# A change to a kernel

A Trainium2 kernel in Tile. Each change is traced through the code before it is run; then its result is given, and at the end why.

## The inputs

From the reference program:

~~~python
D_MODEL = 1024
BATCH = 1
SEQ = 256
DEPTH = 2
N_MIXERS = 2
N_CONV_LAYERS = (DEPTH + 1) // 2
N_ATTN_LAYERS = DEPTH // 2
CONV_WIDTH = 3
N_HEADS = 16
HEAD_DIM = D_MODEL // N_HEADS
MOBA_BLOCK = 256
MOBA_TOPK = 3
Q_CHUNK = 64
ROPE_THETA = 10000.0
PEER_HEADS = 8
PEER_NKEYS = 128
PEER_EXPERTS = PEER_NKEYS * PEER_NKEYS
PEER_QDIM = 128
PEER_HALF = PEER_QDIM // 2
PEER_TOPK = 16
PEER_CHUNK = 128
RMS_EPS = 1e-6
kernel_name = "hybrid_shortconv_moba_peer"
_drawn_inputs = setup_inputs
def setup_inputs(seed: int = 0) -> dict:
    key = jax.random.key(seed)
    ks = jax.random.split(key, 16)
    D = D_MODEL
    f32 = jnp.float32
    x = jax.random.normal(ks[0], (BATCH, SEQ, D), f32)
    norm_mix = 1.0 + 0.01 * jax.random.normal(ks[1], (DEPTH, D), f32)
    norm_ffn = 1.0 + 0.01 * jax.random.normal(ks[2], (DEPTH, D), f32)
    conv_w_in = jax.random.normal(ks[3], (N_CONV_LAYERS, D, 3 * D), f32) * D ** -0.5
    conv_w = jax.random.normal(ks[4], (N_CONV_LAYERS, CONV_WIDTH, D), f32) * 0.5
    conv_w_out = jax.random.normal(ks[5], (N_CONV_LAYERS, D, D), f32) * D ** -0.5
    attn_w_qkv = jax.random.normal(ks[6], (N_ATTN_LAYERS, D, 3 * N_HEADS * HEAD_DIM), f32) * D ** -0.5
    attn_w_o = jax.random.normal(ks[7], (N_ATTN_LAYERS, N_HEADS * HEAD_DIM, D), f32) * (N_HEADS * HEAD_DIM) ** -0.5
    peer_w_q = jax.random.normal(ks[8], (DEPTH, D, PEER_HEADS * PEER_QDIM), f32) * D ** -0.5
    peer_k1 = jax.random.normal(ks[9], (DEPTH, PEER_NKEYS, PEER_HALF), f32) * PEER_HALF ** -0.5
    peer_k2 = jax.random.normal(ks[10], (DEPTH, PEER_NKEYS, PEER_HALF), f32) * PEER_HALF ** -0.5
    peer_u = jax.random.normal(ks[11], (DEPTH, PEER_EXPERTS, D), f32) * D ** -0.5
    peer_v = jax.random.normal(ks[12], (DEPTH, PEER_EXPERTS, D), f32) * D ** -0.5
    norm_final = 1.0 + 0.01 * jax.random.normal(ks[13], (D,), f32)
    return {"x": x, "norm_mix": norm_mix, "norm_ffn": norm_ffn,
            "conv_w_in": conv_w_in, "conv_w": conv_w, "conv_w_out": conv_w_out,
            "attn_w_qkv": attn_w_qkv, "attn_w_o": attn_w_o,
            "peer_w_q": peer_w_q, "peer_k1": peer_k1, "peer_k2": peer_k2,
            "peer_u": peer_u, "peer_v": peer_v, "norm_final": norm_final}
def setup_inputs(seed=0):
    import zlib
    import numpy as np
    out = dict(_drawn_inputs(seed))
    spreads = {}
    factors = {'norm_mix': 4.686,
     'norm_ffn': 32.795,
     'peer_w_q': 3.505,
     'peer_k1': 3.56,
     'peer_k2': 3.546,
     'peer_u': 3.867,
     'peer_v': 3.494,
     'norm_final': 30.22}
    for name, (base, spread) in spreads.items():
        noise = np.random.default_rng([zlib.crc32(name.encode()), seed]).standard_normal(out[name].shape)
        drawn = base * np.exp(spread * noise) if base else spread * noise
        out[name] = jnp.asarray(drawn.astype(out[name].dtype))
    for name, factor in factors.items():
        out[name] = (out[name] * factor).astype(out[name].dtype)
    return out
~~~

## The kernel

This version passes the check below. Parts that the changes do not touch are left out, as marked.

~~~python
from collections import deque
from contextlib import ExitStack
import numpy as np
import concourse.bass as bass
import concourse.tile as tile
from concourse import mybir
from concourse._compat import with_exitstack
F32 = mybir.dt.float32
F32R = mybir.dt.float32r
F16 = mybir.dt.float16
BF16 = mybir.dt.bfloat16
I32 = mybir.dt.int32
U32 = mybir.dt.uint32
AF = mybir.ActivationFunctionType
OP = mybir.AluOpType
AX = mybir.AxisListType
PSUM = bass.MemoryType.PSUM
T = 256
D = 1024
# ... lines 20 to 32 left out
def trunk_kernel(ctx: ExitStack, tc, x, norm_mix, norm_ffn, conv_w_in, conv_w, conv_w_out,
# ... lines 34 to 37 left out
    sb = ctx.enter_context(tc.tile_pool(name="sb", bufs=1))
# ... lines 39 to 45 left out
    HI = [sb.tile([128, 1024], F32R, name=f"hi{i}") for i in range(3)]
    LO = [sb.tile([128, 1024], F32R, name=f"lo{i}") for i in range(3)]
    X2 = sb.tile([128, 8, 512], F32R, name="x2")
    XH, XL = X2[:, :, 0:256], X2[:, :, 256:512]
# ... lines 50 to 52 left out
    B = [psum[:, i * 512:i * 512 + 512] for i in range(8)]
    x_dram = dr.tile([128, 2 * D], F32, name="x_dram")
    XT = [xo[:, i * D:i * D + D] for i in range(2)]
# ... lines 56 to 62 left out
    ident = sb.tile([128, 128], F32, name="ident")
# ... lines 64 to 66 left out
    rstd = sb.tile([128, 2], F32, name="rstd")
    newt = sb.tile([128, 2], F32, name="newt")
    part = sb.tile([128, 2], F32, name="part")
    one = sb.tile([128, 1], F32, name="one")
    idle = sb.tile([128, 1], F32, name="idle")
    def scratch(off, n):
        return big[:, off:off + n]
# ... lines 74 to 99 left out
    on_pool, on_dve, halved = set(range(3)), set(), {0}
    hi_dve = set()
    state = {"dma": 0, "tr": 0, "split": 0, "use": 0}
# ... lines 103 to 129 left out
    def turn_to(n):
        while state["tr"] <= min(n, NI - 1):
            m = state["tr"]
            if is_u(m):
                dve.transpose(TR[m % 3].rearrange("p b (g i) -> p g b i", g=4),
                              RAW[m % 3].rearrange("p (g m) -> p g m", m=256))
            state["tr"] += 1
            issue()
    def split_to(n):
        while state["split"] <= min(n, NI - 1):
            m = state["split"]
            if is_u(m):
                turn_to(m)
            src = TR[m % 3].rearrange("p b e -> p (b e)") if is_u(m) else RAW[m % 3]
            if m in hi_dve:
                dve.tensor_copy(HI[m % 3], src)
            else:
                for c in range(0, 1024, 512) if m == 0 else (0,):
                    w = slice(c, c + (512 if m == 0 else 1024))
                    act.activation(HI[m % 3][:, w], src[:, w], AF.Copy)
            eng = pool if (is_u(m) or m in on_pool) and m not in on_dve else dve
            k = 2 if eng is pool and (is_u(m) or m in halved) else 1
            for h in range(k):
                c = slice(1024 // k * h, 1024 // k * h + 1024 // k)
                eng.tensor_sub(LO[m % 3][:, c], src[:, c], HI[m % 3][:, c])
            state["split"] += 1
            issue()
# ... lines 157 to 182 left out
    def pause(n=1):
        for _ in range(n):
            side.append((0.0, None, 0))
    def add(c, f, *a, gate=0, **k):
        side.append((c, lambda: f(*a, **k), gate))
    def prefetch(n):
        turn_to(n + 3)
        split_to(n + 2)
# ... lines 191 to 200 left out
    def next_group(mms, after=None, budget=0.0):
# ... lines 202 to 207 left out
        for j in range(4):
            for a in range(m):
                mms[a](HI[(n + a) % 3], LO[(n + a) % 3], j)
        state["use"] += m
        if after:
            after()
        prefetch(n + m - 1)
# ... lines 215 to 218 left out
    x_in = scratch(5 * D, 2 * D)
    GN = scratch(D, D)
    lo4, hi4 = B[0:4], B[4:8]
# ... lines 222 to 224 left out
    def load_gain(w, l):
        act.dma_start(GN, bass.AP(tensor=w.tensor, offset=w.offset + l * D, ap=[[0, 128], [1, D]]))
    def turn_gain(gb):
        for h in range(2):
            act.activation(gb[h].rearrange("p (c q j) -> p q c j", q=4, j=32),
                           GN.rearrange("p (q c j) -> p q c j", q=4, j=32)[:, :, 4 * h:4 * h + 4], AF.Copy, scale=-0.5)
    gr8 = scratch(7 * D + 128, 128)[0:8]
# ... lines 232 to 239 left out
    jp = scratch(7 * D, 128).bitcast(I32)
# ... lines 241 to 243 left out
    dve.tensor_scalar(ident, jp, 0.0, None, op0=OP.is_equal)
    ones = scratch(256, 128)
    dve.memset(ones, 1.0)
    i16 = ident.bitcast(BF16)
    def warm(n):
        for _ in range(n):
            pe.matmul(B[0][:, 0:256], i16[:, 0:128], i16, start=True, stop=True)
    warm(WARM - 8)
    gT = sb.tile([128, 8], F32, name="gT")
    pe.transpose(lo4[3][:, 0:8], gr8, ident[0:8, 0:8])
    dve.tensor_copy(gT, lo4[3][:, 0:8])
    warm(11)
    def load_keys(l):
        kk = scratch(28416, 128)
        act.dma_start(kk[:, 0:64], peer_k1[l])
        act.dma_start(kk[:, 64:128], peer_k2[l])
        return kk
    def late_consts():
        pool.iota(iota_t, pattern=[[1, 64], [0, 2]], base=0, channel_multiplier=0,
                  allow_small_or_imprecise_dtypes=True)
        def turned():
            pe.transpose(B[7][:, 32:56], cwr[0:24], ident[0:24, 0:24])
            dve.tensor_copy(cwT, B[7][:, 32:56].rearrange("p (a b) -> p a b", b=8))
        pause()
        add(0.0, turned)
    junk = scratch(2 * D, D)
    def residual(bank, i, h):
        v = XT[i].rearrange("p (c q j) -> p c q j", q=4, j=32)[:, :, 2 * h:2 * h + 2]
        dve.tensor_tensor(v, bank.rearrange("p (q c j) -> p c q j", q=2, j=32), v, op=OP.add)
        v = XT[i].rearrange("p (c r) -> p c r", r=128)[:, :, 64 * h:64 * h + 64]
        act.activation(junk[:, 0:512].rearrange("p (c r) -> p c r", r=64), v, AF.Square,
                       accum_out=ssq[:, 2 * i + h:2 * i + h + 1])
    def begun(i):
        dve.tensor_scalar(part[:, i:i + 1], ssq[:, 2 * i:2 * i + 1], 1.0 / D, EPS, op0=OP.mult, op1=OP.add)
    def mean(i):
        a = slice(i, i + 1)
        dve.tensor_scalar(var[:, a], ssq[:, 2 * i + 1:2 * i + 2], 1.0 / D, part[:, a], op0=OP.mult, op1=OP.add)
        act.activation(newt[:, a], var[:, a], AF.Sqrt)
    def root(i):
        a = slice(i, i + 1)
        dve.reciprocal(rstd[:, a], newt[:, a])
        dve.tensor_scalar(newt[:, a], rstd[:, a], rstd[:, a], var[:, a], op0=OP.mult, op1=OP.mult)
        dve.tensor_scalar(rstd[:, a], newt[:, a], 3.0, rstd[:, a], op0=OP.subtract, op1=OP.mult)
    def rms(banks):
        residual(banks[0], 0, 0)
        begun(0)
        residual(banks[1], 0, 1)
# ... lines 291 to 301 stand in the diff
                pe.transpose(bk[:, c * 128:c * 128 + 128],
# ... lines 303 to 314 stand in the diff
    def chunk(c):
        bk = hi4[c % 4][:, c // 4 * 256:c // 4 * 256 + 256]
        for i in range(2):
            pe.transpose(bk[:, i * 128:i * 128 + 128], XT[i][:, c * 128:c * 128 + 128], ident)
        act.activation(XH[:, c], bk, AF.Copy, scale=gT[:, c:c + 1])
        dve.scalar_tensor_tensor(XL[:, c], bk, gT[:, c:c + 1], XH[:, c], op0=OP.mult, op1=OP.subtract)
    R = scratch(384, 256)
    def normed(c):
        v = scratch(3 * D + c % 2 * 256, 256)
        pool.tensor_tensor(v, XH[:, c].bitcast(F32), XL[:, c].bitcast(F32), op=OP.add)
        dve.tensor_tensor(v, v, R, op=OP.mult)
        act.activation(XH[:, c], v, AF.Copy)
        dve.tensor_sub(XL[:, c], v, XH[:, c])
    def norm_in():
# ... lines 329 to 331 left out
        split_to(0)
# ... lines 333 to 335 left out
    def norm_behind(b):
        if b == 1:
            for i in range(2):
                kept(i, 1)
                squares(i, 0)
                begun(i)
        elif b == 2:
            for c in range(4, 8):
                chunk(c)
        elif b == 3:
            for i in range(2):
                squares(i, 1)
            for i in range(2):
                mean(i)
            for i in range(2):
                root(i)
                dve.tensor_scalar(scratch(i * 128, 128), ident, rstd[:, i:i + 1], -0.5, op0=OP.mult, op1=OP.mult)
            late_consts()
        elif b == 4:
            for i in range(2):
                pe.matmul(hi4[0][:, i * 128:i * 128 + 128], ones, scratch(i * 128, 128), start=True, stop=True)
            load_gain(norm_ffn, 0)
            load_keys(0)
        elif b > 4:
# ... lines 360 to 401 stand in the diff
        turn_to(n)
        tile3 = lambda a: (HI[(m + a) % 3], LO[(m + a) % 3])
        def added(i, h):
            v = XT[i].rearrange("p (c q j) -> p c q j", q=4, j=32)[:, :, 2 * h:2 * h + 2]
            dve.tensor_tensor(v, banks[2 * i + h].rearrange("p (q c j) -> p c q j", q=2, j=32), v, op=OP.add)
        def weighed(i, h):
            c = slice(512 * h, 512 * h + 512)
            dve.tensor_tensor(xn[i][:, c], XT[i][:, c], gb[h], op=OP.mult)
        def p(a, t, *kinds):
            for kind in kinds:
                part(a, t, kind, HI[(n + a) % 3], LO[(n + a) % 3])
        for a, j in ((0, 0), (1, 0), (0, 1), (2, 0), (1, 1), (2, 1), (0, 2), (0, 3), (1, 2)):
            mms[a](*tile3(a), j)
        state["use"] += 1
        on_pool.update((n, n + 1, n + 2))
        halved.update((n, n + 1))
# ... lines 418 to 421 left out
        split_to(n)
        turned(0, 0)
        first(0, 0)
        parted(0, 0)
        for a, j in ((1, 3), (2, 2), (2, 3)):
            mms[a](*tile3(a), j)
        state["use"] += 2
        split_to(n + 1)
        added(1, 0)
        added(1, 1)
        weighed(1, 0)
        weighed(1, 1)
        split_to(n + 2)
        p(0, 0, "hh", "hl")
        p(1, 0, "hh", "hl")
        p(0, 0, "lh")
# ... lines 438 to 443 stand in the diff
        p(1, 1, "hh")
        p(0, 1, "hl", "lh")
        state["use"] += 1
        prefetch(n + 1)
        p(1, 1, "hl", "lh")
        turned(0, 1)
        first(0, 1)
        turned(1, 1)
        first(1, 1)
        p(2, 0, "lh")
# ... lines 454 to 461 stand in the diff
    def mm_wstat(banks, b):
        def f(hi, lo):
            passes = ((hi, XH), (lo, XH), (hi, XL))
            order = [(c, p) for p in range(3) for c in range(8)]
            if b == 7:
                order = [(c, p) for c in range(8) for p in range(3)]
            elif b == 0:
                order = [(c, p) for p in (0, 2, 1) for c in range(8)]
            for c, p in order:
                w, xx = passes[p]
                pe.matmul(banks[c // 2][:, (c % 2) * 256:(c % 2) * 256 + 256], w[:, c * 128:c * 128 + 128], xx[:, b],
                          start=(b == 0 and p == 0 and c % 2 == 0), stop=(b == 7 and p == 2), skip_group_check=True)
        return f
    def mm_tok(banks, sh, sl, first, last):
        def f(hi, lo):
            passes = ((sh, hi), (sl, hi), (sh, lo))
            order = [(j, p) for j in range(4) for p in (0, 1)] + [(j, 2) for j in range(4)]
            if first:
                order = [(j, p) for p in (0, 2, 1) for j in range(4)]
            for n, (j, p) in enumerate(order):
                x, w = passes[p]
                pe.matmul(banks[j], x[:, j // 2 * 128:j // 2 * 128 + 128], w[:, j % 2 * 512:j % 2 * 512 + 512],
                          start=(first and p == 0), stop=(last and n >= 8))
        return f
    def mm_bank(banks, sh, sl, first, last):
        def f(hi, lo, j):
            t, c = slice(j // 2 * 128, j // 2 * 128 + 128), slice(j % 2 * 512, j % 2 * 512 + 512)
            pe.matmul(banks[j], sh[:, t], hi[:, c], start=first, stop=False)
            pe.matmul(banks[j], sl[:, t], hi[:, c], start=False, stop=False)
            pe.matmul(banks[j], sh[:, t], lo[:, c], start=False, stop=last)
        return f
    def rows_out(banks, gb, after, order=None):
        for c in range(5):
            if c == 0 and order:
                f = mm_bank(banks, XH[:, c], XL[:, c], True, False)
                next_item(lambda hi, lo: [f(hi, lo, j) for j in order])
            else:
                next_item(mm_tok(banks, XH[:, c], XL[:, c], c == 0, False))
# ... lines 500 to 511 stand in the diff
    def query_part(a, t, kind, hi, lo):
        w, x = {"hh": (hi, XH), "hl": (hi, XL), "lh": (lo, XH)}[kind]
# ... lines 514 to 557 stand in the diff
        uc = scratch(12352, 2048).rearrange("p (c t) -> p c t", t=256)
        norm_in()
        for b in range(8):
            next_item(mm_wstat(lo4, b), 1.0)
            norm_behind(b)
        drain_side()
        pool.memset(uT[:, :, 0:2], 0.0)
        for b in range(8):
            next_item(mm_wstat(hi4, b))
            if b < 5:
                normed(b + 3)
            if 1 < b < 6:
                s = slice(2 * b - 4, 2 * b - 2)
                dve.tensor_tensor(cT[:, s], lo4[b - 2].rearrange("p (c t) -> p c t", t=256),
                                  R[:, None].to_broadcast([128, 2, 256]), op=OP.mult)
        for j in range(4):
            s = slice(2 * j, 2 * j + 2)
            add(0.6, lambda j=j, s=s: dve.tensor_mul(
                uT[:, s, 2:258], cT[:, s], hi4[j].rearrange("p (c t) -> p c t", t=256)))
            for c in range(2 * j, 2 * j + 2):
                def f(c=c):
                    act.activation(uc[:, c], uT[:, c, 0:256], AF.Copy, scale=cwT[:, 0, c:c + 1])
                    for k in (1, 2):
                        dve.scalar_tensor_tensor(uc[:, c], uT[:, c, k:k + 256], cwT[:, k, c:c + 1], uc[:, c],
                                                 op0=OP.mult, op1=OP.add)
                add(0.9, f)
        n = state["use"] + 8
        on_pool.add(n + 1)
        for b in range(8):
            next_item(mm_wstat(lo4, b), 2.4, b < 7)
        drain_side()
        def out_lo(j):
            s = slice(2 * j, 2 * j + 2)
            dve.tensor_sub(XL[:, s], lo4[j].rearrange("p (c t) -> p c t", t=256), XH[:, s])
        for j in range(4):
            s = slice(2 * j, 2 * j + 2)
            y = lo4[j].rearrange("p (c t) -> p c t", t=256)
            dve.tensor_mul(y, uc[:, s], y)
            act.activation(XH[:, s], y, AF.Copy)
            if j:
                out_lo(j - 1)
            else:
                split_to(n + 1)
        out_lo(3)
        prefetch(n - 1)
        rows_out(hi4, lo4[1::2], {2: lambda: turn_gain(lo4[1::2])})
    def qkv_first(banks):
        return [mm_bank(banks, XH[:, a], XL[:, a], a == 0, False) for a in range(2)]
    def attn_mixer():
        qr = scratch(8192, 2048).rearrange("p (b c) -> p b c", b=2)
        kr = scratch(10240, 2048).rearrange("p (b c) -> p b c", b=2)
        va = scratch(12288, 2048).rearrange("p (b c) -> p b c", b=2)
        qT = scratch(14336, 4096).rearrange("p (c a t) -> p c a t", a=2, t=256)
        kT = scratch(29328, 2048).rearrange("p (c t) -> p c t", t=256)
        on = scratch(18944, 2048).rearrange("p (b c) -> p b c", b=2)
        S = scratch(20992, 16 * 384).rearrange("p (a b s) -> p a b s", b=2, s=384)
# ... lines 614 to 624 left out
        def consts():
            dve.tensor_scalar(sinT[:, :, 32:64], sinT[:, :, 0:32], -1.0, None, op0=OP.mult)
            dve.tensor_copy(identb, ident)
            dve.tensor_scalar(maskb, jp, 0.0, NEG, op0=OP.is_gt, op1=OP.mult)
            for i in range(2):
                for v in (cosT, sinT):
                    dve.tensor_scalar(v[:, i], v[:, i], rstd[:, i:i + 1], None, op0=OP.mult)
        load_keys(1)
        for i in range(2):
            for h in range(2):
                add(0.3, squares, i, h)
            add(0.3, begun, i)
        pause()
        for i in range(2):
            add(0.3, mean, i)
        pause()
        for i in range(2):
            add(0.6, root, i)
        add(0.0, act.activation, idle, one, AF.Exp)
        add(1.0, consts)
        def rope(dst, banks, i, h):
            cs = cosT[:, i, None, None, :].to_broadcast([128, 8, 2, 32])
            src = banks[2 * i + h].rearrange("p (h s c) -> p h s c", s=2, c=32)
            d = dst[:, i, h * 512:h * 512 + 512].rearrange("p (h s c) -> p h s c", s=2, c=32)
            add(0.6, dve.tensor_tensor, d, src, cs, op=OP.mult)
            v = banks[2 * i + h].rearrange("p (h c) -> p h c", c=64)
            add(0.6, dve.tensor_tensor, v, v, sinT[:, i, None].to_broadcast([128, 8, 64]), op=OP.mult)
            for s in range(2):
                add(0.4, dve.tensor_tensor, d[:, :, s], src[:, :, 1 - s], d[:, :, s], op=OP.add)
        def turn(src, c, bk):
# ... lines 655 to 673 left out
        def soft(p, bks):
# ... lines 675 to 678 left out
            dve.tensor_scalar(m, m, -0.125, None, op0=OP.mult)
            dve.tensor_tensor(m[:, :, 1], m[:, :, 1], m[:, :, 2], op=OP.min)
            for a in range(2):
                h = 2 * p + a
                act.activation(S[:, p, a, 0:128], bks[a][:, 0:128], AF.Exp, bias=m3[:, h, 0:1], scale=0.125,
                               accum_out=sm[:, 0, h:h + 1])
                act.activation(S[:, p, a, 128:384], bks[a][:, 128:384], AF.Exp, bias=m3[:, h, 1:2],
                               scale=0.125, accum_out=sm[:, 1, h:h + 1])
        def turn_k(h):
            for c in range(2):
                turn(kr, 4 * h + 2 * c, hi4[h + 2 * c])
                put_k(4 * h + 2 * c, hi4[h + 2 * c])
        def heads(*ps):
            for f in (scores, soft):
                for p in ps:
                    f(p, hi4[p % 2::2])
        def ptr(p):
            b0, b1 = hi4[p % 2::2]
            for a in range(2):
                pe.transpose(b0[:, a * 128:a * 128 + 128], S[:, p, a, 0:128], ident)
                for j in range(2):
                    pe.transpose(b1[:, a * 256 + j * 128:a * 256 + j * 128 + 128],
                                 S[:, p, a, 128 + 128 * j:256 + 128 * j], ident)
            act.activation(PT[p % 3][:, :, 0:128], b0[:, 0:256].rearrange("p (a s) -> p a s", a=2), AF.Copy)
            dve.tensor_copy(PT[p % 3][:, :, 128:384], b1.rearrange("p (a s) -> p a s", a=2))
        def run_heads(b):
            if b == 0:
                turn_k(0)
                for i in range(2):
                    rope(kr, hi4, i, 1)
                drain_side()
            elif b == 2:
                scores(0, hi4[0::2])
                turn_k(1)
                soft(0, hi4[0::2])
            elif b < 6:
                heads(2 * b - 5, 2 * b - 4)
# ... lines 716 to 721 stand in the diff
            n = state["use"] - 3 * (g == 0)
            if g == 0:
                on_pool.update(range(n + 15, n + 20))
                halved.update((n + 16, n + 17))
                hi_dve.update(range(n + 21, n + 26))
            if g:
                next_group(qkv_first(banks), None, 2.5 * (g == 1))
            if g == 2:
                run_heads(0)
            for b in range(2 if g else 3, 8):
                next_item(mm_tok(banks, XH[:, b], XL[:, b], False, b == 7), 2.5 * (g < 2))
                if g == 2:
                    run_heads(b)
            if g == 0:
                drain_side()
                for h in range(2):
                    for i in range(2):
                        rope(qr, lo4, i, h)
                    pause(2 - h)
                    for c in range(2):
                        add(0.2, turn, qr, 4 * h + 2 * c, lo4[h + 2 * c])
                        add(0.2, put_q, 4 * h + 2 * c, lo4[h + 2 * c])
            if g == 1:
                drain_side()
                for i in range(2):
                    rope(kr, hi4, i, 0)
                drain_side()
        for h in range(2):
            act.activation(va[:, 0, h * 512:h * 512 + 512], lo4[h], AF.Copy, scale=rstd[:, 0:1])
            dve.tensor_scalar(va[:, 1, h * 512:h * 512 + 512], lo4[2 + h], rstd[:, 1:2], None, op0=OP.mult)
        drain_side()
        dve.reciprocal(sm, sm)
        def pv(p):
            for a in range(2):
                h = 2 * p + a
                c, o = slice(h * 64, h * 64 + 64), slice(h % 8 * 64, h % 8 * 64 + 64)
                pt = PT[p % 3][:, a]
                o0, o1 = lo4[h // 8][:, o], lo4[2 + h // 8][:, o]
# ... lines 760 to 762 left out
        def close(hh):
            for i in range(2):
                dve.tensor_tensor(on[:, i, hh * 512:hh * 512 + 512].rearrange("p (h c) -> p h c", c=64),
                                  lo4[2 * i + hh].rearrange("p (h c) -> p h c", c=64),
                                  sm[:, i, 8 * hh:8 * hh + 8, None].to_broadcast([128, 8, 64]), op=OP.mult)
        def fin(j):
            bk = hi4[j]
            for cc in range(2):
                for i in range(2):
                    pe.transpose(bk[:, cc * 256 + i * 128:cc * 256 + i * 128 + 128],
                                 on[:, i, (2 * j + cc) * 128:(2 * j + cc) * 128 + 128], ident)
            v = bk.rearrange("p (c t) -> p c t", t=256)
            act.activation(XH[:, 2 * j:2 * j + 2], v, AF.Copy)
            dve.tensor_sub(XL[:, 2 * j:2 * j + 2], v, XH[:, 2 * j:2 * j + 2])
# ... lines 777 to 782 left out
                close(0)
            if p == 9:
                close(1)
            if p >= 8:
                fin(p - 8)
        preload()
        load_gain(norm_ffn, 1)
        def late():
            for j in (2, 3):
                fin(j)
        rows_out(lo4, hi4[2:4], {0: late, 1: lambda: turn_gain(hi4[2:4])}, (0, 2, 1, 3))
    def peer(l):
        base = 95 * 256
        S = scratch(base, 4096).rearrange("p (b h s n) -> p b h s n", b=2, h=8, s=2)
        qT = scratch(80 * 256, 2048).rearrange("p (h t) -> p h t", t=256)
        qs = scratch(60 * 256, 1024).rearrange("p (t c) -> p t c", t=2)
        vp = [xbuf[:, 128 * i:128 * i + 128].bitcast(F16).rearrange("p (g a) -> p g a", a=16) for i in range(2)]
        hot = [scratch(base + 2048 * i, 2048).bitcast(F16).rearrange("p (g n a) -> p g n a", a=16, n=16)
               for i in range(2)]
        o = base + 4096
        cand = scratch(o, 8 * 66).rearrange("p (h c) -> p h c", c=66)
# ... lines 804 to 811 left out
        e12 = scratch(o + 2496, 512).rearrange("p (b s n) -> p b s n", b=2, s=2)
        gg = scratch(o + 3008, 256).rearrange("p (b h n) -> p b h n", b=2, h=8)
        gs = scratch(o + 3264, 16).rearrange("p (b h) -> p b h", b=2)
        picks = hi4[3][:, 0:256].bitcast(F16).rearrange("p (s m r) -> p s m r", s=2, r=2)
        values = hi4[3][:, 256:384].bitcast(F16).rearrange("p (g a) -> p g a", a=16)
        side1 = hi4[3][:, 384:512].rearrange("p (h n) -> p h n", h=8)
        room = lambda a, n: hi4[3][:, a:a + n].bitcast(U32)
        gr = hi4[3][:, 384:400].rearrange("p (b h) -> p b h", b=2)
        io16 = scratch(o + 3280, 8).bitcast(F16)
        st16 = scratch(o + 3408, 8).bitcast(F16)
        kbd = scratch(o + 3536, 256)
        kk = scratch(28416, 128)
        Q0 = state["use"] - 3
        U0 = Q0 + H
        V0 = U0 + NK
        on_pool.update(range(Q0, U0))
        V0 = U0 + NK
        on_dve.update(range(V0 - 4, V0))
        act.dma_start(x_dram, xo)
        pool.iota(io16, pattern=[[1, 16]], base=0, channel_multiplier=0, allow_small_or_imprecise_dtypes=True)
        for a0, n, first, width in ((0, 1, 0, 1), (1, 2, 16, 8), (3, 4, 32, 4), (7, 9, 48, 2)):
            pool.iota(st16[:, a0:a0 + n], pattern=[[width, n]], base=first, channel_multiplier=0,
                      allow_small_or_imprecise_dtypes=True)
        pool.iota(f15, pattern=[[0, 8], [0, 16]], base=15, channel_multiplier=0)
        pool.memset(kbd, 0.0)
        def keys():
# ... lines 838 to 845 stand in the diff
                pe.matmul(o, w, X2[:, b], start=(b == 0), stop=False, skip_group_check=True)
            else:
                pe.matmul(o, w, XH[:, b], start=(b == 0), stop=False)
                pe.matmul(o, w, XL[:, b], start=False, stop=False)
        def lower(o, lo, b):
            pe.matmul(o[:, 0:256], lo[:, b * 128:b * 128 + 128], XH[:, b], start=False, stop=(b == 7),
                      skip_group_check=(o.shape[-1] == 512))
        def products(o, hi, lo):
            for b in range(8):
                upper(o, hi, b)
            for b in range(8):
                lower(o, lo, b)
        def q_mm(a):
            def f(hi, lo):
                for t in range(2):
# ... lines 861 to 869 stand in the diff
                for h in range(2):
                    for t in range(2):
                        pe.transpose(bk[:, h * 256 + t * 128:h * 256 + t * 128 + 128],
                                     qs[:, t, (2 * hh + h) * 128:(2 * hh + h) * 128 + 128], ident)
                act.activation(qT[:, 4 * g + 2 * hh:4 * g + 2 * hh + 2].rearrange("p h t -> p (h t)"), bk, AF.Copy)
        def score(i, h, bk):
            for hh in range(2):
                pe.matmul(bk[:, hh * 256:hh * 256 + 256], qT[:, h + hh, i * 128:i * 128 + 128], kbd,
                          start=True, stop=True)
            act.activation(S[:, i, h:h + 2].rearrange("p h s n -> p (h s n)"), bk, AF.Copy)
        def topk(groups, cost):
            for lo in (0, 8):
                for v, m, p in groups:
                    add(cost, dve.max, m[:, lo:lo + 8], v)
                for v, m, p in groups:
                    add(cost, dve.max_index, p[:, lo:lo + 8], m[:, lo:lo + 8], v)
                if lo == 0:
# ... lines 887 to 890 left out
        def tables(i):
            act.activation(vp[i][:, 0:8, 0:1], if16[:, i, 0, :, 0:1], AF.Copy)
            act.activation(vp[i][:, 8:16], if16[:, i, 1], AF.Copy)
        def hits(i, c, ends, op):
            dve.tensor_tensor(hot[i][:, 8 * c:8 * c + 8].rearrange("p h n (a r) -> p (h n) a r", r=2),
                              picks[:, c, :, None].to_broadcast([128, 128, 8, 2]),
                              ends.rearrange("p (a r) -> p a r", r=2)[:, None].to_broadcast([128, 128, 8, 2]), op=op)
        def ask(h):
            for i in range(2):
                add(0.3, score, i, h, hi4[h % 4 + i], gate=(Q0 + 7 if h < 4 else U0 + 2))
        ask(0)
        for h in range(0, 8, 2):
            if h < 6:
                ask(h + 2)
            for i in range(2):
                topk([(S[:, i, h + a, s], v16[:, i, h + a, s], i16[:, i, s, h + a])
# ... lines 907 to 917 stand in the diff
            add(0.4, dve.tensor_copy, numb, i16[:, i])
            add(0.3, dve.tensor_copy, if16[:, i], numb)
            add(0.4, dve.tensor_tensor, vp[i][:, 0:8, 1:16], numb[:, 0, :, 1:16], if16[:, i, 0, :, 0:15], op=OP.subtract)
            add(0.3, dve.tensor_copy, side1, v16[:, i, :, 1])
            for a0, n, first, width in ((0, 1, 0, 16), (1, 2, 16, 8), (3, 4, 32, 4), (7, 8, 48, 2), (15, 1, 64, 1)):
                add(0.4, dve.tensor_tensor,
                    cand[:, :, first:first + n * width].rearrange("p h (a c) -> p h a c", c=width),
                    v16[:, i, :, 0, a0:a0 + n, None].to_broadcast([128, 8, n, width]),
                    side1[:, :, None, 0:width].to_broadcast([128, 8, n, width]), op=OP.add)
# ... lines 927 to 931 left out
            add(0.3, dve.tensor_tensor, gg[:, i], side1, ts[:, i, :, 0:1].to_broadcast([128, 8, 16]),
# ... lines 933 to 939 left out
            add(0.6, dve.tensor_copy, pf, room(128, 256)[:, :, None].to_broadcast([128, 256, 2]))
# ... lines 941 to 946 left out
            add(2.3, dve.tensor_tensor, hot[i], hot[i], values[:, :, None].to_broadcast([128, 16, 16, 16]), op=OP.mult)
# ... lines 948 to 950 left out
        pause()
        add(0.8, dve.tensor_reduce, gs, gg, axis=AX.X, op=OP.add)
        add(0.2, dve.reciprocal, gr, gs)
        add(0.8, dve.tensor_tensor, gg, gg, gr[:, :, :, None].to_broadcast([128, 2, 8, 16]), op=OP.mult)
        lists = (B[4][:, 0:256], B[4][:, 256:512], B[5][:, 0:256])
        def listed():
            for i in range(2):
                t = slice(i * 128, i * 128 + 128)
                pe.transpose(lists[0][:, t], e12[:, i, 0], ident)
                pe.transpose(lists[1][:, t], e12[:, i, 1], ident)
                pe.transpose(lists[2][:, t], gg[:, i].rearrange("p h n -> p (h n)"), ident)
            e1, e2 = (v.rearrange("p (s b t) -> p s b t", b=TOK // 2, t=2) for v in lists[0:2])
            for hf, rows in enumerate((((e1, 0.0), (e2, 0.0), (e2, -64.0)), ((e2, 0.0), (e2, -64.0), (e1, -64.0)))):
                for r, (e, less) in enumerate(rows):
                    act.activation(eT[hf][:, :, :, r], e, AF.Copy, bias=less)
            act.activation(gT2[:, :, 0], gates, AF.Copy, scale=GSC)
# ... lines 967 to 973 left out
        def prod(before=NI, last=T):
# ... lines 975 to 1005 left out
        def g_side(hf, banks, gate):
# ... lines 1007 to 1034 left out
            def mult(s):
# ... lines 1036 to 1046 left out
        add(0.0, st.update, listed=True)
        g_side(0, hi4, U0 + 64)
        before = len(side)
# ... lines 1050 to 1052 left out
        WL = [XL[:, 0:4], XL[:, 4:8]]
        def wsplit(m):
            a = A[:, 4 * m:4 * m + 4]
            act.activation(WH[m % 2], a, AF.Copy)
            dve.tensor_sub(WL[m % 2], a, WH[m % 2])
        def u_last(hi, lo):
            o = u_bank(NK - 1)
            for b in range(8):
                upper(o, hi, b)
                lower(o, lo, b)
# ... lines 1063 to 1066 left out
            state.pop("last")()
# ... lines 1068 to 1071 left out
        def v_args(k):
            m = k // 4
            return hi4, WH[m % 2][:, k % 4], WL[m % 2][:, k % 4], k == 0, k == NK - 1
        def v_mm(k):
            mm = mm_tok(*v_args(k))
            def f(hi, lo):
                mm(hi, lo)
                prod(state["use"] - 1)
            return f
        for k in range(NK - 3):
# ... lines 1082 to 1091 left out
            if k == 80:
                if l == 0:
                    turn_gain(lo4[2:4])
                else:
                    act.activation(GN, GN, AF.Copy, scale=-0.5)
                    for h in range(2):
                        act.activation(lo4[2 + h], GN[:, 512 * h:512 * h + 512], AF.Copy)
            next_item(v_mm(k), 1.7)
# ... lines 1100 to 1106 stand in the diff
            dve.scalar_tensor_tensor(yy.rearrange("p (c j) -> p c j", j=32),
                                     XT[i].rearrange("p (c q j) -> p q c j", q=4, j=32)[:, q], rstd[:, i:i + 1],
                                     lo4[2 + q // 2][:, q % 2 * 256:q % 2 * 256 + 256].rearrange("p (c j) -> p c j", j=32),
                                     op0=OP.mult, op1=OP.mult)
        def store(eng, i, h):
            eng.dma_start(out[0, i * 128:(i + 1) * 128, 512 * h:512 * h + 512],
                          y[:, i * D + h * 512:i * D + h * 512 + 512])
        def after():
            rms(hi4)
            for q in range(2):
                pool.tensor_tensor(y[:, D + q * 256:D + q * 256 + 256].rearrange("p (c j) -> p c j", j=32),
                                   XT[1].rearrange("p (c q j) -> p q c j", q=4, j=32)[:, q],
                                   GN[:, q * 256:q * 256 + 256].rearrange("p (c j) -> p c j", j=32), op=OP.mult)
            begun(1)
            closing(0, 0)
            residual(hi4[3], 1, 1)
# ... lines 1123 to 1125 left out
            mean(1)
            closing(0, 3)
            store(sp, 0, 1)
            root(1)
            act.activation(y[:, D:D + 512], y[:, D:D + 512], AF.Copy, scale=rstd[:, 1:2])
# ... lines 1131 to 1134 left out
        next_group(closes, after)
# ... lines 1136 to 1147 left out
def kernel(**inputs):
# ... lines 1149 to 1155 left out
    for name, a in [(n, np.ascontiguousarray(inputs[n])) for n in _INS] + [('rope_cos', cos), ('rope_sin', sin)]:
        arrays[f"in_{name}_dram"] = a
        args.append(nc.dram_tensor(f"in_{name}_dram", a.shape, _mybir.dt.from_np(a.dtype), kind="ExternalInput").ap())
    for i, (shape, dtype) in enumerate(_OUTS):
        dt = _mybir.dt.from_np(np.dtype(dtype))
        args.append(nc.dram_tensor(f"out_{i}_dram", shape, dt, kind="ExternalOutput").ap())
# ... lines 1162 to 1165 left out
~~~

## The check

Each version is built for the chip and then run in the instruction-level simulator with its race detector on. The run must end, and the outputs must be finite and agree with the reference within bounds. A version can fail by a data race, a semaphore race, a deadlock, NaN or inf, wrong values, a read of memory that it has not written, or a refusal by the build. The simulator fills memory that was never written with NaN and refuses most reads of bytes that still belong to an earlier tile. Tile gives a tile its slot at its first write; tiles of one tag take their slots in the order in which the code first writes them, while other ready work may be reordered; a deadlock over slots is found when the kernel is built.

## Change 1, to the kernel above

~~~diff
--- before.py
+++ after.py
@@ -291,11 +291,8 @@
         mean(0)
         residual(banks[2], 1, 0)
         root(0)
-    def norm_parts(free, gb):
+    def norm_parts(free, xh, xl):
         xn = [scratch(3 * D + i * D, D) for i in range(2)]
-        def scaled(i, h):
-            s = slice(512 * h, 512 * h + 512)
-            dve.scalar_tensor_tensor(xn[i][:, s], XT[i][:, s], rstd[:, i:i + 1], gb[h], op0=OP.mult, op1=OP.mult)
         def turned(i, h):
             bk = free[2 * i + h]
             for c in range(4):
@@ -303,12 +300,12 @@
                              xn[i][:, h * 512 + c * 128:h * 512 + c * 128 + 128], ident)
         def first(i, h):
             s, t = slice(4 * h, 4 * h + 4), slice(i * 128, i * 128 + 128)
-            act.activation(XH[:, s, t], free[2 * i + h].rearrange("p (c t) -> p c t", t=128), AF.Copy)
+            act.activation(xh[:, s, t], free[2 * i + h].rearrange("p (c t) -> p c t", t=128), AF.Copy)
         def parted(i, h):
             s, t = slice(4 * h, 4 * h + 4), slice(i * 128, i * 128 + 128)
             v = free[2 * i + h].rearrange("p (c t) -> p c t", t=128)
-            dve.tensor_sub(XL[:, s, t], v, XH[:, s, t])
-        return scaled, turned, first, parted
+            dve.tensor_sub(xl[:, s, t], v, xh[:, s, t])
+        return turned, first, parted
     def kept(i, h):
         dve.tensor_copy(XT[i][:, 512 * h:512 * h + 512].rearrange("p (c q j) -> p c q j", q=4, j=32),
                         x_in[:, (2 * h + i) * 512:(2 * h + i) * 512 + 512].rearrange("p (q c j) -> p c q j", q=4, j=32))
@@ -360,42 +357,9 @@
             if b == 5:
                 dve.tensor_copy(R, hi4[0][:, 0:256])
             normed(b - 5)
-    def turnover(mms, banks, free, gb, fill):
-        scaled, turned, first, parted = norm_parts(free, gb)
-        m = state["use"]
-        n = m + 3
-        split_to(m + 2)
-        turn_to(n)
-        tile3 = lambda a: (HI[(m + a) % 3], LO[(m + a) % 3])
-        for a, j in ((0, 0), (1, 0), (0, 1), (2, 0), (1, 1), (2, 1)):
-            mms[a](*tile3(a), j)
-        for a in range(2):
-            for j in (2, 3):
-                mms[a](*tile3(a), j)
-        mms[2](*tile3(2), 2)
-        state["use"] += 3
-        on_pool.update((n, n + 1, n + 2))
-        halved.update((n, n + 1))
-        residual(banks[0], 0, 0)
-        begun(0)
-        residual(banks[1], 0, 1)
-        mean(0)
-        split_to(n)
-        root(0)
-        scaled(0, 0)
-        turned(0, 0)
-        mms[2](*tile3(2), 3)
-        split_to(n + 1)
-        first(0, 0)
-        residual(banks[2], 1, 0)
-        def last_residual():
-            residual(banks[3], 1, 1)
-            parted(0, 0)
-            begun(1)
-        fill(n, scaled, turned, first, parted, last_residual)
-    def turnover_late(mms, banks, gb, part):
+    def turnover(mms, banks, free, gb, part, xh, xl, summed=lambda i: None):
         xn = [scratch(3 * D + i * D, D) for i in range(2)]
-        _, turned, first, parted = norm_parts(banks, gb)
+        turned, first, parted = norm_parts(free, xh, xl)
         m = state["use"]
         n = m + 3
         split_to(m + 2)
@@ -438,6 +402,7 @@
         turned(1, 0)
         first(1, 0)
         parted(1, 0)
+        summed(0)
         p(2, 0, "hh", "hl")
         p(0, 1, "hh")
         p(1, 0, "lh")
@@ -454,8 +419,13 @@
         p(2, 1, "hh", "hl", "lh")
         parted(0, 1)
         parted(1, 1)
+        summed(1)
         state["use"] += 2
         prefetch(n + 2)
+    def squared(i):
+        for h in range(2):
+            squares(i, h)
+        begun(i)
     def squares(i, h):
         act.activation(junk[:, 0:512], XT[i][:, 512 * h:512 * h + 512], AF.Square,
                        accum_out=ssq[:, 2 * i + h:2 * i + h + 1])
@@ -500,12 +470,13 @@
             if c in after:
                 after[c]()
         turnover([mm_bank(banks, XH[:, 5 + a], XL[:, 5 + a], False, a == 2) for a in range(3)],
-                 banks, hi4, gb, first_three(head_part))
+                 banks, hi4, gb, head_part, QH, QL, squared)
+    QH, QL = (scratch(5 * D + 2048 * a, 2048).bitcast(F32R).rearrange("p (c t) -> p c t", t=256) for a in range(2))
     def head_bank(g, t):
         return lo4[2 * g + t]
     def head_part(a, t, kind, hi, lo):
         g, bp = HEADS[a]
-        w, x = {"hh": (hi, XH), "hl": (hi, XL), "lh": (lo, XH)}[kind]
+        w, x = {"hh": (hi, QH), "hl": (hi, QL), "lh": (lo, QH)}[kind]
         for b in range(2):
             pe.matmul(head_bank(g, t), x[:, 2 * bp + b, t * 128:t * 128 + 128], w[:, b * 512:b * 512 + 512],
                       start=(bp == 0 and kind == "hh" and b == 0), stop=(bp == 3 and kind == "lh" and b == 1))
@@ -514,44 +485,6 @@
         for j in range(2):
             pe.matmul(lo4[2 * t + j], x[:, a, t * 128:t * 128 + 128], w[:, j * 512:j * 512 + 512],
                       start=(a == 0 and kind == "hh"), stop=False)
-    def first_three(part):
-        def fill(n, scaled, turned, first, parted, last_residual):
-            def p(a, t, *kinds):
-                for kind in kinds:
-                    part(a, t, kind, HI[(n + a) % 3], LO[(n + a) % 3])
-            p(0, 0, "hh", "lh")
-            last_residual()
-            p(1, 0, "hh")
-            p(0, 0, "hl")
-            p(1, 0, "hl", "lh")
-            mean(1)
-            split_to(n + 2)
-            root(1)
-            scaled(1, 0)
-            p(2, 0, "hh")
-            turned(1, 0)
-            p(2, 0, "hl")
-            scaled(0, 1)
-            scaled(1, 1)
-            first(1, 0)
-            parted(1, 0)
-            for a in range(3):
-                p(a, 1, "hh")
-            p(0, 1, "lh", "hl")
-            state["use"] += 1
-            prefetch(n + 1)
-            p(1, 1, "lh", "hl")
-            turned(0, 1)
-            first(0, 1)
-            turned(1, 1)
-            first(1, 1)
-            p(2, 0, "lh")
-            p(2, 1, "lh", "hl")
-            parted(0, 1)
-            parted(1, 1)
-            state["use"] += 2
-            prefetch(n + 2)
-        return fill
     def conv_mixer():
         cT = scratch(8192, 2048).rearrange("p (c t) -> p c t", t=256)
         uT = scratch(10240, 8 * 258).rearrange("p (c t) -> p c t", t=258)
@@ -716,6 +649,7 @@
             elif b == 6:
                 heads(7)
                 ptr(0)
+        pool.memset(ones, 1.0)
         for a in range(2):
             pool.memset(qT[64 - 64 * a:128 - 64 * a, :, a], 0.0)
         for g, banks in ((0, lo4), (1, hi4), (2, lo4)):
@@ -838,8 +772,7 @@
             pe.transpose(B[7][:, 0:128], kk, ident)
             for s in range(2):
                 act.activation(kbd[64 * s:64 * s + 64, 128 * s:128 * s + 128], B[7][64 * s:64 * s + 64, 0:128], AF.Copy)
-        pause()
-        add(0.0, keys)
+        add(0.0, keys, gate=Q0 + 7)
         def upper(o, hi, b):
             w = hi[:, b * 128:b * 128 + 128]
             if o.shape[-1] == 512:
@@ -861,9 +794,41 @@
                     for kind in ("hh", "hl", "lh"):
                         head_part(a, t, kind, hi, lo)
             return f
+        factors = hi4[0][:, 256:512]
+        kept_x = scratch(640, 256)
+        def roots():
+            for i in range(2):
+                mean(i)
+            act.activation(kept_x, factors, AF.Copy)
+            for i in range(2):
+                root(i)
+                dve.tensor_scalar(scratch(i * 128, 128), ident, rstd[:, i:i + 1], None, op0=OP.mult)
+        def normed_x(h):
+            if h == 0:
+                for i in range(2):
+                    pe.matmul(factors[:, i * 128:i * 128 + 128], ones, scratch(i * 128, 128), start=True, stop=True)
+            parts = []
+            for hh in range(2):
+                for i in range(2):
+                    r, t = factors[:, i * 128:i * 128 + 128], slice(i * 128, i * 128 + 128)
+                    bk = hi4[2 * i + hh].rearrange("p (c t) -> p c t", t=128)
+                    if (i, hh) == (0, 0):
+                        parts.append((0, 0, 2, t, bk[:, 0:2], r))
+                        parts.append((0, 2, 4, t, kept_x.rearrange("p (c t) -> p c t", t=128), r))
+                    else:
+                        parts.append((hh, 4 * hh, 4 * hh + 4, t, bk, r))
+            if h == 0:
+                for _, c, e, t, v, r in parts:
+                    dve.tensor_tensor(v, v, r[:, None].to_broadcast([128, e - c, 128]), op=OP.mult)
+            for hh, c, e, t, v, r in parts:
+                if hh == h:
+                    act.activation(XH[:, c:e, t], v, AF.Copy)
+            for hh, c, e, t, v, r in parts:
+                if hh == h:
+                    (pool if c == 2 else dve).tensor_sub(XL[:, c:e, t], v, XH[:, c:e, t])
         def q_out(g):
             for t in range(2):
-                act.activation(qs[:, t], head_bank(g, t), AF.Copy)
+                act.activation(qs[:, t], head_bank(g, t), AF.Copy, scale=rstd[:, t:t + 1])
         def q_turn(g):
             for hh in range(2):
                 bk = hi4[2 * g + hh]
@@ -907,11 +872,16 @@
                       for a in range(2) for s in range(2)], 0.3)
         run_side(0.0)
         for a in range(3, H):
+            if a == 6:
+                state["rest"] = lambda: q_turn(0)
             next_item(q_mm(a), 2.8)
-            if a == 4:
+            if a == 3:
+                roots()
+            elif a == 4:
                 q_out(0)
-            if a == 5:
-                q_turn(0)
+                normed_x(0)
+            elif a == 5:
+                normed_x(1)
         q_out(1)
         for i in range(2):
             numb = hi4[3][:, 0:256].rearrange("p (s h n) -> p s h n", s=2, h=8)
@@ -1100,7 +1070,7 @@
         y = scratch(3 * D, 2 * D)
         closes = [mm_bank(*v_args(NK - 3 + a)) for a in range(3)]
         if l == 0:
-            turnover_late(closes, hi4, lo4[2:4], query_part)
+            turnover(closes, hi4, hi4, lo4[2:4], query_part, XH, XL)
             return
         def closing(i, q):
             yy = y[:, i * D + q * 256:i * D + q * 256 + 256]
~~~

### Trace

1. The hunks, in order.
 - `norm_parts` loses `scaled`. `first` and `parted` now write `xh`, `xl`.
 - Old `turnover` goes, and `turnover_late` becomes `turnover` with `free, xh, xl, summed`.
 - `summed(0)` and `summed(1)` are inserted, and `squared` is added.
 - `rows_out` passes `head_part, QH, QL, squared`. `QH, QL` are big columns 5120..7168 and 7168..9216. `head_part` reads them.
 - `first_three` goes.
 - `attn_mixer` gains `pool.memset(ones, 1.0)` on columns 256..384.
 - `keys` is gated at `Q0 + 7`.
 - `factors` (hi4[0], columns 256..512), `kept_x` (640..896), `roots` and `normed_x` are new. `q_out` scales by `rstd`.
 - The `q_mm` loop is reordered, with `q_turn(0)` stored in `state["rest"]`.
 - The closing call for l == 0 passes `XH, XL`.

2. Does the algebra hold? `root` computes (rstd²·var − 3)·rstd, about −2/rms. `turn_gain` stores −0.5·gain. `weighed` gives x·(−0.5·gain), so Q is unnormalised. `q_out` multiplies row t by −2/rms, and the product is x·gain/rms. In `roots` the diagonal is `ident` times rstd with no −0.5, so `normed_x` also gives x·gain/rms. The old −0.5 in `norm_behind` belonged to an input path whose gain had no such factor. The scale is right on both paths.

3. Are the PSUM banks free in `turnover`? For l = 0, banks = free = hi4 and gb = lo4[1], lo4[3].
 - The printed order finishes (2,0) and (2,1) before `turned(0, 0)`, so hi4[0] has all its products. Lines 418 to 421 are left out, and they would hold `added(0, ..)` and `weighed(0, ..)`.
 - `weighed(1, 0)` and `weighed(1, 1)` read gb before `p(0, 1, "hh")` can write lo4[1].
 - For l = 1, banks = lo4 and gb = hi4[2], hi4[3]. `weighed(1, 1)` precedes `turned(1, 0)` (hi4[2]) and `turned(1, 1)` (hi4[3]). `added(1, 0)` and `added(1, 1)` read lo4[2] and lo4[3] before the first `p`.
 The dependencies are on tracked tiles, so Tile orders them.

4. Who owns QH and QL before the write? At l = 0, x_in (5120..7168) has been taken by `kept`, and cT (8192..10240) was last read by `tensor_mul` into uT, which the convolution output needs. At l = 1, qr (8192..10240) is dead after `put_q`. jp sits at 7168..7296 and is read for `ident`. QL at l = 0 precedes the peer stage, whose A indices (4m..4m+3, 256 columns each) appear to cover the same columns. Lines 614 to 624 are left out and nothing can be charged to them. qs (15360), qT (20480) and S (24320) do not touch Q.

5. Does `squared` have its inputs? `summed(0)` comes after both `added(0, h)`. It squares XT[0] in two halves into `ssq[:, 0]` and `ssq[:, 1]`, and `begun(0)` reads `ssq[:, 0]`. `summed(1)` does the same for columns 2 and 3. `part` inside `begun` is the outer tile, not `turnover`'s parameter, because `begun` closes over the outer function. `mean` at a = 3 reads `ssq[:, 1]` and `ssq[:, 3]`. All were written.

6. Do the transposed values survive until used? After `turned`, hi4[2i+h] holds four chunks. The loop runs a = 3 (`roots`), a = 4 (`q_out(0)`, `normed_x(0)`), a = 5 (`normed_x(1)`), then a = 6 with q_turn(0) due. `keys` writes B[7] = hi4[3] and `ask(0)` writes hi4[0], hi4[1]. Both are gated at Q0 + 7, which the use count cannot reach before the item a = 6. How `rest` is consumed is left out.

7. First trip of `normed_x(0)`. `kept_x` took hi4[0] columns 256..512, chunks 2 and 3 of token half 0, before the matmul overwrites them. Each `pe.matmul(factors[..], ones, scratch(i * 128, 128), start=True, ...)` clears only written-bits. Columns 0..256 keep their data, as the Trainium skill's PSUM page says. `ones` was set at start for l = 0 and again in `attn_mixer` for l = 1. The contents are right: every partition gets rstd[t].

8. Operand legality of each new instruction.
 - The pool subtraction for c == 2 has `kept_x`, XH and XL, all SBUF. That is legal for GpSimd.
 - `act.activation(XH[..], v)` reads PSUM, and the DVE subtraction reads PSUM v with SBUF XH. One PSUM input each.
 - The multiplication is `dve.tensor_tensor(v, v, r[:, None].to_broadcast([128, e - c, 128]), op=OP.mult)`. Here `r = factors[:, i * 128:...]`, a slice of hi4[0], and `factors` has no SBUF copy.

9. Are both inputs really PSUM? The parts at h = 0:
 - (0, 0, 2): v = hi4[0][0:256], PSUM; r = hi4[0][256:384], PSUM.
 - (0, 2, 4): v = `kept_x`, SBUF; r PSUM. Legal.
 - hh 0, i 1: v = hi4[2], r = hi4[0][384:512]. Both PSUM.
 - hh 1, i 0: v = hi4[1]. Both PSUM.
 - hh 1, i 1: v = hi4[3]. Both PSUM.
 So four of five multiplications take two tensor inputs from PSUM. The Trainium skill's PSUM page allows a VectorE instruction at most one. Given two, the chip reads the second as zeros without an error. `r` is a full tensor along the free dimension, not a [P, 1] pointer scalar, so that exception does not apply. The older path met the same need through `dve.tensor_copy(R, hi4[0][:, 0:256])` and multiplied by SBUF `R`. No line makes such a copy here.

10. Consequence. Either the instruction is refused as an illegal operand pair, or, if it runs under the chip's rule, v becomes zero for six of eight chunks of token half 0 and for all of token half 1. XH and XL then lose those activations and the expert products are wrong. The skill does not say whether the builder checks this pair.

11. Remaining places. The gate on `keys` precedes the scores that need kbd, since `keys` is added before `ask(0)` with the same gate. The QH bitcast to F32R is written by ACT and QL by DVE in that dtype, so the matmul operands agree. The closing l == 0 call keeps hi4 for both banks and free, as before.

12. Weighing. Data flow, banks and scale close. The fault is the two-PSUM-input multiplication in `normed_x(0)`, present on every schedule. Being an operand rule, it would most likely be met when the kernel is built; wrong values are the next possibility. The forecast is a refusal by the build, held with moderate confidence because the checker's behaviour is not printed.

Verdict before the run: the build refuses it (chance of passing: 36 in 100).

### Result

The version was refused by the build.

~~~text
AssertionError: tensor_tensor: in0 and in1 cannot both be in PSUM; an instruction reads at most one non-scalar input from PSUM (copy one to SBUF first)
  line 1133, in kernel: trunk_kernel(tc, *args)
  line 1107, in trunk_kernel: peer(0)
  line 882, in peer: normed_x(0)
  line 822, in normed_x: dve.tensor_tensor(v, v, r[:, None].to_broadcast([128, e - c, 128]), op=OP.mult)
~~~

## Trying a fix

Step 9 found this fault. At line 822, reached from normed_x(0) in peer(0), in0 is v in hi4[0] and in1 is r, cut from factors in the same PSUM bank. The factors need an SBUF copy, as norm_behind makes in R.

~~~diff
--- before.py
+++ after.py
@@ -808,8 +808,9 @@
                 for i in range(2):
                     pe.matmul(factors[:, i * 128:i * 128 + 128], ones, scratch(i * 128, 128), start=True, stop=True)
+                dve.tensor_copy(R, factors)
             parts = []
             for hh in range(2):
                 for i in range(2):
-                    r, t = factors[:, i * 128:i * 128 + 128], slice(i * 128, i * 128 + 128)
+                    r, t = R[:, i * 128:i * 128 + 128], slice(i * 128, i * 128 + 128)
                     bk = hi4[2 * i + hh].rearrange("p (c t) -> p c t", t=128)
                     if (i, hh) == (0, 0):
~~~

Each product now reads one operand from SBUF R, so at most v is in PSUM. R spans columns 384 to 640, beside ones and kept_x and overlapping neither; its printed readers are in the convolution input stage. The risks are an unprinted live value in those columns and a second fault that the refusal hid, such as the stored q_turn(0) or a QH, QL overlap. These leave good but not certain odds. Chance of passing: 80 in 100.

The patched version was refused by the build.

~~~text
DOES NOT COMPILE: [INTERNAL_ERROR] [NCC_INLA001] Unhandled exception with message: === BIR verification failed ===
Reason: Instruction output is consumed by FP32r matmult I-1169 but is not rounded to FP32r
Instruction: I-113
Opcode: Iota
Instruction Source: (Iota: I-113)Source Kernel "kernel:"File "kernel.py",line 241
Output index: 0
Argument AP:
Access Pattern: [[32768,128],[1,128]]
Offset: 7168
Memory Location: {big_65}@SB<0,16512>(128x131072)#Internal DebugInfo: <big_65||[128, 32768]>
[cut]
~~~

### A second try, on top of the first

The first fault is gone; this one was hidden behind it. The verifier objects that Iota I-113 fills 128 columns of big at offset 7168 without FP32r rounding, bytes it ties to FP32r matmult I-1169. That is jp, scratch(7 * D, 128); QL starts at 5 * D + 2048 = 7168, so chunk 0 of its first token half lies there, and head_part reads it. parted rewrites those columns, so the check likely goes by location rather than by order. QH likewise overlaps x_in, and QL overlaps cT and qr. The line that sets QH, QL is at fault. The queries need storage written only as F32R. X2 is that; A likely takes all of big. The repair keeps unnormalised queries in XH, XL and runs normed after the last query item, with R from roots.

~~~diff
--- before.py
+++ after.py
@@ -471,11 +471,10 @@
                 after[c]()
         turnover([mm_bank(banks, XH[:, 5 + a], XL[:, 5 + a], False, a == 2) for a in range(3)],
-                 banks, hi4, gb, head_part, QH, QL, squared)
-    QH, QL = (scratch(5 * D + 2048 * a, 2048).bitcast(F32R).rearrange("p (c t) -> p c t", t=256) for a in range(2))
+                 banks, hi4, gb, head_part, XH, XL, squared)
     def head_bank(g, t):
         return lo4[2 * g + t]
     def head_part(a, t, kind, hi, lo):
         g, bp = HEADS[a]
-        w, x = {"hh": (hi, QH), "hl": (hi, QL), "lh": (lo, QH)}[kind]
+        w, x = {"hh": (hi, XH), "hl": (hi, XL), "lh": (lo, XH)}[kind]
         for b in range(2):
             pe.matmul(head_bank(g, t), x[:, 2 * bp + b, t * 128:t * 128 + 128], w[:, b * 512:b * 512 + 512],
@@ -796,36 +795,14 @@
             return f
         factors = hi4[0][:, 256:512]
-        kept_x = scratch(640, 256)
         def roots():
             for i in range(2):
                 mean(i)
-            act.activation(kept_x, factors, AF.Copy)
             for i in range(2):
                 root(i)
                 dve.tensor_scalar(scratch(i * 128, 128), ident, rstd[:, i:i + 1], None, op0=OP.mult)
-        def normed_x(h):
-            if h == 0:
-                for i in range(2):
-                    pe.matmul(factors[:, i * 128:i * 128 + 128], ones, scratch(i * 128, 128), start=True, stop=True)
-                dve.tensor_copy(R, factors)
-            parts = []
-            for hh in range(2):
-                for i in range(2):
-                    r, t = R[:, i * 128:i * 128 + 128], slice(i * 128, i * 128 + 128)
-                    bk = hi4[2 * i + hh].rearrange("p (c t) -> p c t", t=128)
-                    if (i, hh) == (0, 0):
-                        parts.append((0, 0, 2, t, bk[:, 0:2], r))
-                        parts.append((0, 2, 4, t, kept_x.rearrange("p (c t) -> p c t", t=128), r))
-                    else:
-                        parts.append((hh, 4 * hh, 4 * hh + 4, t, bk, r))
-            if h == 0:
-                for _, c, e, t, v, r in parts:
-                    dve.tensor_tensor(v, v, r[:, None].to_broadcast([128, e - c, 128]), op=OP.mult)
-            for hh, c, e, t, v, r in parts:
-                if hh == h:
-                    act.activation(XH[:, c:e, t], v, AF.Copy)
-            for hh, c, e, t, v, r in parts:
-                if hh == h:
-                    (pool if c == 2 else dve).tensor_sub(XL[:, c:e, t], v, XH[:, c:e, t])
+        def spread_roots():
+            for i in range(2):
+                pe.matmul(factors[:, i * 128:i * 128 + 128], ones, scratch(i * 128, 128), start=True, stop=True)
+            dve.tensor_copy(R, factors)
         def q_out(g):
             for t in range(2):
@@ -881,8 +858,8 @@
             elif a == 4:
                 q_out(0)
-                normed_x(0)
-            elif a == 5:
-                normed_x(1)
+                spread_roots()
         q_out(1)
+        for c in range(8):
+            normed(c)
         for i in range(2):
             numb = hi4[3][:, 0:256].rearrange("p (s h n) -> p s h n", s=2, h=8)
~~~

Every FP32r query operand now comes from X2, whose printed writers are all F32R, so neither the iota nor the F32 tiles in big can feed one. normed already served the convolution input, and Tile orders its writes between the last query product and the first expert product. The risks are an unprinted use of R or of columns 3072 to 3584, small rounding from XH plus XL, and another hidden fault in the gates or the stored q_turn(0). Chance of passing: 77 in 100.

The patched version passed the check.

The build finds neither operand rule broken, and the values agree. The patch cures both faults but takes back part of the change: `QH`, `QL` and `normed_x` go, and `normed` runs after the last `q_mm`, not behind items 4 and 5. "Every FP32r query operand now comes from X2" is too wide: `w` is `hi` or `lo`. Line 241 is left out, so that its iota fills `jp` is an inference. So are `A`'s extent, the location rule, and that I-1169 is a product of `head_part` reading `QL`. The simulator settles nothing about a chip.

## Why change 1 failed

The first message states its rule: an instruction reads at most one non-scalar input from PSUM. The Trainium skill's PSUM page gives the same limit for VectorE, and says that the chip reads a second such input as zeros without an error. `r` spans 128 columns, so the pointer-scalar exception does not cover it. The convolution input path obeys the rule: `dve.tensor_copy(R, hi4[0][:, 0:256])` in `norm_behind` puts its factors in SBUF. The removed `scaled` obeyed it too: it took `rstd` as a pointer scalar and had only `gb[h]` in PSUM.

The second message points to another rule: as the message puts it, the iota's output is consumed by an FP32r matmult but is not rounded to FP32r. `bitcast(F32R)` on columns of `big` changes the view and rounds nothing that F32 or I32 writers leave there. `first` and `parted` do write `QH` and `QL` as F32R before `head_part` reads them, yet the build still charges the iota at offset 7168, so it likely does not let the later writes cancel the earlier one. Before the change, `head_part` read `XH` and `XL`, which lie in `X2`, a tile declared F32R.

On a chip. The build refuses this version, so no program exists and nothing reaches a chip.

The trace in hindsight. The forecast of a refusal by the build was right. Step 9 decided the first message, by sorting each pair of `parts` into PSUM or SBUF. Its four of five stands on recount, as do step 10's six of eight chunks for token half 0 (two of hi4[0], four of hi4[1]). The result settles step 10's doubt: the builder does check the pair.

The trace missed the second fault. Step 4 saw that `jp` lies at 7168..7296 under QL, but asked only who owned the columns. Step 11 passed the F32R view by its writers ACT and DVE, "so the matmul operands agree"; the build charged the iota instead. Step 12 therefore named one fault where the version had two.

The patched version passed without `QH`, `QL` and `normed_x`. It therefore says nothing of step 4's ownership of those columns, which leaned on left-out lines, nor of the in-place products in hi4. It did run with `keys` gated and with `q_turn(0)` in `state["rest"]`, so what step 6 left open about `rest` did no harm there. It no longer reads the transposed values in hi4 at items 4 and 5, so it does not test whether the gate would have protected them.

To carry over. When a change multiplies PSUM banks in place by a factor built by matmul, list the memory of both tensor inputs of every new VectorE instruction. A broadcast view wider than [P, 1] still counts as a PSUM input until it has been copied to SBUF. When a matmul operand moves to an F32R view of a shared tile, list the tile's other writers too, not only the latest.
